# A change to a kernel

A Trainium2 kernel in raw Bass. Each change is traced through the code before it is run; then its result is given, and at the end why.

## The inputs

From the reference program:

~~~python
D_MODEL = 1024
BATCH = 1
SEQ = 1024
DEPTH = 2
CHUNK = 64
D_MIX = D_MODEL
M_HEADS = 4
M_HEAD_DIM = 128
M_WIDTH = M_HEADS * M_HEAD_DIM
CONV_K = 4
A_HEADS = 8
A_KV_HEADS = 2
A_HEAD_DIM = 64
A_WIDTH = A_HEADS * A_HEAD_DIM
A_KV_WIDTH = A_KV_HEADS * A_HEAD_DIM
WINDOW = 128
WIN_CHUNKS = WINDOW // CHUNK
ROPE_THETA = 10000.0
D_FF = 4 * D_MODEL
EPS = 1e-6
SPLIT_SIZES = (M_WIDTH, M_WIDTH, M_WIDTH, M_HEADS, M_HEADS, M_WIDTH, A_WIDTH, A_KV_WIDTH, A_KV_WIDTH)
P_IN = sum(SPLIT_SIZES)
kernel_name = 'hymba_mlstm_swa_block'
_drawn_inputs = setup_inputs
def setup_inputs(seed: int = 0) -> dict:
    key = jax.random.key(seed)
    ks = jax.random.split(key, 16)
    f32 = jnp.float32
    x = jax.random.normal(ks[0], (BATCH, SEQ, D_MODEL), f32)
    norm1_g = 1.0 + 0.02 * jax.random.normal(ks[1], (DEPTH, D_MODEL), f32)
    w_in = jax.random.normal(ks[2], (DEPTH, D_MODEL, P_IN), f32) * D_MODEL ** -0.5
    conv_w = jax.random.normal(ks[3], (DEPTH, CONV_K, 2 * M_WIDTH), f32) * CONV_K ** -0.5
    conv_b = 0.02 * jax.random.normal(ks[4], (DEPTH, 2 * M_WIDTH), f32)
    i_bias = 0.1 * jax.random.normal(ks[5], (DEPTH, M_HEADS), f32)
    f_bias = jnp.broadcast_to(jnp.linspace(3.0, 6.0, M_HEADS, dtype=f32), (DEPTH, M_HEADS)) + 0.1 * jax.random.normal(ks[6], (DEPTH, M_HEADS), f32)
    gate_b = jnp.concatenate([i_bias, f_bias], axis=-1)
    mlstm_norm_g = 1.0 + 0.02 * jax.random.normal(ks[7], (DEPTH, M_WIDTH), f32)
    q_norm_g = 1.0 + 0.02 * jax.random.normal(ks[8], (DEPTH, A_HEAD_DIM), f32)
    k_norm_g = 1.0 + 0.02 * jax.random.normal(ks[9], (DEPTH, A_HEAD_DIM), f32)
    sinks = 0.5 * jax.random.normal(ks[10], (DEPTH, A_HEADS), f32)
    w_out = jax.random.normal(ks[11], (DEPTH, D_MIX, D_MODEL), f32) * D_MIX ** -0.5
    norm2_g = 1.0 + 0.02 * jax.random.normal(ks[12], (DEPTH, D_MODEL), f32)
    w_ff1 = jax.random.normal(ks[13], (DEPTH, D_MODEL, D_FF), f32) * D_MODEL ** -0.5
    w_ff2 = jax.random.normal(ks[14], (DEPTH, D_FF, D_MODEL), f32) * D_FF ** -0.5
    return {'x': x, 'norm1_g': norm1_g, 'w_in': w_in, 'conv_w': conv_w, 'conv_b': conv_b,
            'gate_b': gate_b, 'mlstm_norm_g': mlstm_norm_g, 'q_norm_g': q_norm_g, 'k_norm_g': k_norm_g,
            'sinks': sinks, 'w_out': w_out, 'norm2_g': norm2_g, 'w_ff1': w_ff1, 'w_ff2': w_ff2}
def setup_inputs(seed=0):
    import zlib
    import numpy as np
    out = dict(_drawn_inputs(seed))
    spreads = {}
    factors = {'norm1_g': 3.334,
     'conv_b': 6.906,
     'mlstm_norm_g': 5.852,
     'q_norm_g': 8.0,
     'k_norm_g': 8.0,
     'sinks': 8.0}
    for name, (base, spread) in spreads.items():
        noise = np.random.default_rng([zlib.crc32(name.encode()), seed]).standard_normal(out[name].shape)
        drawn = base * np.exp(spread * noise) if base else spread * noise
        out[name] = __import__('jax').numpy.asarray(drawn.astype(out[name].dtype))
    for name, factor in factors.items():
        out[name] = (out[name] * factor).astype(out[name].dtype)
    return out
~~~

## The kernel

This version passes the check below. Parts that the changes do not touch are left out, as marked.

~~~python
import math
from contextlib import ExitStack
import concourse.bass as bass
from concourse import mybir
F32 = mybir.dt.float32
F32R = mybir.dt.float32r
BF16 = mybir.dt.bfloat16
ALU = mybir.AluOpType
ACT = mybir.ActivationFunctionType
AX = mybir.AxisListType
P = 128
D = 1024
S = 1024
DEPTH = 2
NT = S // P
# ... lines 16 to 31 left out
RING = 4
def trunk_kernel(nc, x, wtoken, wstream, rows, norm_g, cols, rope, consts, selector, out):
    LN_KAPPA = math.log(4.0 * math.sqrt(P))
    es = ExitStack()
    with es:
        def sem(name):
            return es.enter_context(nc.semaphore(name))
# ... lines 39 to 66 left out
        raw = [ring_r(f"raw{s}", [P, 4 * GW], F32) for s in range(RING)]
# ... lines 68 to 73 left out
        whi = [br(f"whi{s}", [P, D], F32R) for s in range(RING)]
        br = Region(ahi1_at)
        wlo = [br(f"wlo{s}", [P, D], F32R) for s in range(RING)]
# ... lines 77 to 199 left out
        ps = es.enter_context(nc.psum_tensor("ps", [P, 8, 512], F32))
# ... lines 201 to 213 left out
        s_raw = [sem(f"s_raw{s}") for s in range(RING)]
        w_hi, w_lo, w_more = sem("w_hi"), sem("w_lo"), sem("w_more")
        s_half, s_mult = sem("s_half"), sem("s_mult")
        n_ss, n_v, n_rs, n_y, n_tr, n_hi, n_lo = [sem(f"n_{n}") for n in ("ss", "v", "rs", "y", "tr", "hi", "lo")]
        s_spill = sem("s_spill")
        a_gN, a_ln, a_logf = [sem(f"a_{n}") for n in ("gN", "ln", "logf")]
        a_b, a_bN, a_aN, a_row, a_rz, a_max = [sem(f"a_{n}") for n in ("b", "bN", "aN", "row", "rz", "max")]
        a_eR, a_neg, a_mn, a_em, a_emN = [sem(f"a_{n}") for n in ("eR", "neg", "mn", "em", "emN")]
        a_done, a_ev = sem("a_done"), sem("a_ev")
        a_out = [sem(f"a_out{b}") for b in range(4)]
        b_zq = [sem(f"b_zq{b}") for b in range(2)]
        b_gt = sem("b_gt")
        b_sq, b_ss, b_rs, b_rc, b_rsn, b_add, b_rq = [sem(f"b_{n}") for n in ("sq", "ss", "rs", "rc", "rsn", "add", "rq")]
        b_v = [sem(f"b_v{b}") for b in range(2)]
        b_one = sem("b_one")
        b_qkt, b_qS, b_kp, b_sc, b_max = [sem(f"b_{n}") for n in ("qkt", "qS", "kp", "sc", "max")]
        b_p, b_es, b_pt, b_pa, b_pd, b_pv, b_den, b_rd, b_ctx, b_ct, b_at = [
            sem(f"b_{n}") for n in ("p", "es", "pt", "pa", "pd", "pv", "den", "rd", "ctx", "ct", "at")]
        b_ao = [sem(f"b_ao{b}") for b in range(2)]
        b_go = [sem(f"b_go{b}") for b in range(2)]
        b_g, b_ev, b_tap, b_cv, b_th, b_si, b_gs, b_pad = [
            sem(f"b_{n}") for n in ("g", "ev", "tap", "cv", "th", "si", "gs", "pad")]
# ... lines 236 to 242 stand in the diff
            sem(f"c_{n}") for n in ("num", "kv", "up", "den", "sq", "rs", "hn")]
        c_ht, c_mix, c_mh, c_ml, c_op, c_x, c_ah, c_al = [sem(f"c_{n}") for n in ("ht", "mix", "mh", "ml", "op", "x", "ah", "al")]
        m1_raw = [sem(f"m1_raw{c}") for c in range(2)]
        m1_sum, m1_hi, m1_lo = [sem(f"m1_{n}") for n in ("sum", "hi", "lo")]
        m2_raw, m2_sum, m2_hi, m2_lo = [sem(f"m2_{n}") for n in ("raw", "sum", "hi", "lo")]
        t_sum, t_hi, t_lo = [sem(f"t_{n}") for n in ("sum", "hi", "lo")]
        f_m, f_m1, f_w, f_rel, f_sq, y_m, y_acc = [sem(n) for n in ("f_m", "f_m1", "f_w", "f_rel", "f_sq", "y_m", "y_acc")]
        y_res = sem("y_res")
        u_sum, u_hi, u_lo, u_hst, u_lst = [sem(f"u_{n}") for n in ("sum", "hi", "lo", "hst", "lst")]
        u_ld = [[sem(f"u_ld{b}{i}") for i in range(2)] for b in range(2)]
        STD = 2
        ORD1, ORDZ = (1, 6, 5, 2, 7, 3, 4), (1, 2, 6, 5, 4, 7, 3)
        POS1, POSZ = {r: i for i, r in enumerate(ORD1)}, {r: i for i, r in enumerate(ORDZ)}
        X = 8
        SLOT = {2: 0, 1: 1, 6: 2, 5: 3, 4: 4, 7: 5, 3: 6, X: 7}
        PLAIN = ((1, 2, 7, 4), (6, 5, 3, X))
# ... lines 259 to 281 left out
        def out_raw(k):
            return rx[k - 4][:] if k in (4, 5) else raw[(1 + k if k < 4 else k - 5) % RING][:, 0:D]
        def out_split(eng, l, k):
            if k in (4, 6):
                eng.wait_ge(w_lo, l * U + (UA + UB + RING + {4: 1, 6: 2}[k]))
# ... lines 287 to 291 left out
        @block.sync
        def _(sp):
            sp.dma_start(ident[:], consts[0]).then_inc(s_const, 16)
            def unit_a(l, n, slot):
                sp.wait_ge(w_lo, l * U + max(n + 1, RING))
                sp.dma_start(raw[slot][:], wtoken[l, n]).then_inc(s_raw[slot], 16)
            def unit(l, n, slot):
                sp.wait_ge(w_lo, l * U + (n + 1))
                k = n - (UA + UB)
                at = n - UA if k < 0 else UB + ROW[k]
                sp.dma_start(raw[slot][:, 0:D], wstream[l, at]).then_inc(s_raw[slot], 16)
            for l in range(DEPTH):
                def load_par(l):
                    sp.dma_start(rowp[:], rows[l].partition_broadcast(P)).then_inc(s_par, 16)
                    sp.dma_start(pcol[:], cols[l]).then_inc(s_par, 16)
                    sp.dma_start(sel[:], selector).then_inc(s_par, 16)
                if l == 0:
# ... lines 309 to 315 stand in the diff
                    sp.dma_start(tri[:], consts[1]).then_inc(s_mask, 16)
                for n in range(RING, UA):
                    unit_a(l, n, n % RING)
                def load_qk(i, a):
                    sp.dma_start(zq[a][:], zD[i, :, ZA:ZA + 640]).then_inc(b_zq[a], 16)
                    sp.dma_start(ropeT[a][:], rope[i]).then_inc(b_zq[a], 16)
                sp.wait_ge(a_done, l * (3 * NT) + 2 * NT)
                for a in range(2):
                    sp.wait_ge(a_out[a], l * 96 + 3 * 16 + 1)
                    load_qk(a, a)
                for p in range(3):
                    unit(l, UA + p, (2 + p) % RING)
                sp.wait_ge(s_spill, l * (32 * NT) + 16 * NT)
                alone(sp)
                sp.wait_ge(a_neg, l + 1)
                alone(sp)
                sp.dma_start(rowD[:, 0].rearrange("t h c -> h t c"), Mneg[:].rearrange("h (t c) -> h t c", c=P)).then_inc(r_st, 16)
                sp.wait_ge(a_eR, l + 1)
                alone(sp)
                sp.dma_start(rowD[:, 1].rearrange("t h c -> h t c"), eRow[:].rearrange("h (t c) -> h t c", c=P)).then_inc(r_st, 16)
# ... lines 336 to 341 left out
                def load_b(j, last):
                    if not last:
# ... lines 344 to 350 left out
                        for k in range(3):
                            s = (2 + k) % RING
                            sp.wait_ge(w_lo, l * U + (j * 3 + k) + (UA + RING + 1))
# ... lines 354 to 358 left out
                    else:
                        for k in range(RING):
                            unit(l, UA + UB + k, (1 + k) % RING)
# ... lines 362 to 382 left out
                sp.wait_ge(r_st, (l + 1) * 32)
# ... lines 384 to 411 left out
                def load_x(i, p, store):
                    sp.wait_ge(c_x, l * (2 * NT) + (i * 2 - 2))
# ... lines 414 to 436 left out
                sp.wait_ge(w_lo, l * U + (UA + UB + RING + 2))
# ... lines 438 to 444 left out
                for t in (NT - 2, NT - 1):
                    sp.wait_ge(c_x, l * (2 * NT) + (t * 2 + 4))
# ... lines 447 to 576 left out
        per_layer = [slotA[s] + slotB[s] + slotC[s] for s in range(RING)]
# ... lines 578 to 581 left out
        def unit_raw(n, more=False):
            _, _, c, w = MORE[n // 2] if more else BLOCK[n // 2]
            return raw[n % RING][:].rearrange("p (k c) -> p k c", c=GW)[:, :, c:c + w]
        def unit_in(n, tensors, more=False):
            g, c, _, w = MORE[n // 2] if more else BLOCK[n // 2]
            return tensors[g][:, n % 2 * 4:n % 2 * 4 + 4, c:c + w]
        def ahead(n):
            return {5: (6, 7)}.get(n, ())
        ahi, alo = (ahi0, ahi1, ahi2), (alo0, alo1, alo2)
        @block.scalar
        def _(act):
            def split_a(l, n):
                for m in ahead(n):
                    landed(act, l, m % RING, m // RING, 0)
                    nc.scalar.copy(unit_in(m, ahi, True), unit_raw(m, True))
                landed(act, l, n % RING, n // RING, 0)
                nc.scalar.copy(unit_in(n, ahi), unit_raw(n)).then_inc(w_hi, 1)
            def more_hi(l):
                for m in (2, 3):
                    landed(act, l, m, 0, 0)
                    e = nc.scalar.copy(unit_in(m, ahi, True), unit_raw(m, True))
                e.then_inc(w_more, 1)
            def split_hi(l, slot, before, use, dst):
                landed(act, l, slot, before, use)
                nc.scalar.copy(dst, raw[slot][:, 0:D]).then_inc(w_hi, 1)
            def square(nb, n):
                t = tile_of(nb, n)
                if nb > 0 and nb % 2 == 0:
                    act.wait_ge(y_acc, y_done(nb // 2 - 1, t % 4 // 2))
                else:
                    act.wait_ge(s_x[t], 16)
                act.wait_ge(n_ss, nb * NT + (n + 1))
                nc.scalar.activation(junk[:], xs[:, t, :], ACT.Square, accum_out=ssA[:, n:n + 1]).then_inc(n_ss, 1)
            def norm_hi(nb, n):
                t = tile_of(nb, n)
                act.wait_ge(n_tr, nb * NT + (n + 1 + 2))
# ... lines 618 to 624 stand in the diff
                def evacuate(g, t):
                    b = t % 4
                    q = g * 2 + t // 4
                    act.wait_ge(a_done, l * (3 * NT) + g * NT + (t + 1))
                    act.wait_ge(a_out[b], (l * 96 + q * 16) + 1)
                    if q > 0 and g < 2:
                        act.wait_ge(a_gN, l * NT + (min(g * NT + t, NT + 3) - 3))
                    nc.scalar.copy(zst[b][:, 0:GC[g]], ps[:, G + t % 2, 0:GC[g]]).then_inc(a_ev, 1)
                    act.wait_ge(a_ev, l * (3 * NT) + g * NT + (t + 1 + 2))
                    act.dma_start(zD[tile_of(l * 2, t) if g == 0 else t, :, G0[g]:G0[g] + GC[g]], zst[b][:, 0:GC[g]]).then_inc(a_out[b], 16)
                def square_qk(a, T, n):
                    act.wait_ge(b_zq[a], n * 32 + 32)
                    if a == 0:
                        act.wait_ge(b_rq, T + 1)
                    else:
                        act.wait_ge(b_ss, T)
                    nc.scalar.activation(rc[:], zq[a][:], ACT.Square).then_inc(b_sq, 1)
# ... lines 642 to 652 stand in the diff
                    if 2 <= t < 6:
                        if t == 2 and l > 0:
                            act.wait_ge(y_m, l * YM)
                        split_a(l, t)
                    if t >= 1:
                        evacuate(0, t - 1)
                evacuate(0, NT - 1)
                act.wait_ge(a_gN, (l + 1) * NT)
                nc.scalar.activation(gab[:].rearrange("p (t h) -> p t h", h=MH), gN[:, :, 4:8], ACT.Abs).then_inc(a_ln, 1)
                act.wait_ge(a_ln, l * 3 + 1)
                nc.scalar.activation(gex[:], gab[:], ACT.Exp, scale=-1.0).then_inc(a_ln, 1)
                act.wait_ge(a_ln, l * 3 + 2)
                nc.scalar.activation(gln[:], gex[:], ACT.Ln, bias=1.0).then_inc(a_ln, 1)
                act.wait_ge(n_y, (l * 2 + 1) * NT)
                act.wait_ge(s_spill, l * (32 * NT) + 16 * NT)
                for t in range(NT):
                    if t < 4:
# ... lines 670 to 682 left out
                def step_b(j, last):
# ... lines 684 to 729 left out
                    def split(k, jj):
                        s = (2 + k) % RING
# ... lines 732 to 757 left out
                def decays(j, p, first):
                    i = j * 2 + p
                    T = l * NT + i
                    act.wait_ge(c_msk, T + 1)
# ... lines 762 to 767 left out
                def att_hi(j, p):
                    T = l * NT + j * 2 + p
                    act.wait_ge(c_in[p], (l * 4 + j) * 32 + 32)
                    act.wait_ge(c_op, T * 2 + 2)
# ... lines 772 to 776 left out
                def split_out(k):
                    if k in (4, 5):
                        act.wait_ge(s_par, l * 80 + 80)
                    else:
                        s = (1 + k if k < 4 else k - 5) % RING
                        landed(act, l, s, slotA[s] + slotB[s], k // 6)
                    nc.scalar.copy(woh[ROW[k]], out_raw(k)).then_inc(w_hi, 1)
# ... lines 784 to 794 left out
                def square_x(j, p):
                    i = j * 2 + p
                    act.wait_ge(c_x, l * (2 * NT) + (i * 2 + 2))
# ... lines 798 to 801 left out
                split_out(2)
                decays(0, 1, False)
                for k in range(3, 8):
                    split_out(k)
                mix_hi(0, 0); att_hi(0, 1)
                squares(0, 1)
                decays(1, 0, False)
                mix_hi(0, 1); att_hi(1, 0); square_x(0, 1)
                def chunk(j, p, jn):
                    decays(jn, 1 - p, False); squares(j, p); att_hi(jn, 1 - p); mix_hi(j, p); square_x(j, p)
                with act.Fori(1, NT // 2 - 1) as j:
                    chunk(j, 0, j); chunk(j, 1, j + 1)
                J = NT // 2 - 1
                chunk(J, 0, J)
                squares(J, 1); mix_hi(J, 1); square_x(J, 1)
                def plain_hi(i, q):
                    act.wait_ge(m1_raw[i], l * (16 * CH) + 32)
# ... lines 819 to 825 stand in the diff
                    r = ORD1[pos]
                    if isinstance(j, int) and j == 1 and c == 0:
                        act.wait_ge(f_m, l * FM + {1: 4, 6: 7, 5: 7, 2: 4, 7: 4, 3: 8, 4: 4}[r])
                    else:
                        act.wait_ge(f_m, made(l, j, c - 1, r))
                    if r in (1, 2, 4):
                        act.wait_ge(m1_raw[c], l * (16 * CH) + (j * 32 + 32))
                    else:
                        act.wait_ge(m1_sum, l * (4 * (CH - STD)) + (j * 8 + (4 * (c - STD) + {5: 1, 6: 2, 7: 3, 3: 4}[r])))
                    nc.scalar.copy(w1s[:, SLOT[r], 0, :], w1_from(r)).then_inc(m1_hi, 1)
                def plain_hidden(i, n, a, th):
                    act.wait_ge(f_m, l * FM + (4 * i + n + 1))
                    u = uf[i][:, {(0, 0): A11, (0, 1): A21, (1, 0): A12, (1, 1): A22}[a, th], :]
                    nc.scalar.activation(u, ps[:, 4 * i + th * 2 + a, :], ACT.Relu).then_inc(f_rel, 1)
                    act.wait_ge(f_rel, l * (4 * CH) + (4 * i + n + 1))
                    nc.scalar.activation(u, u, ACT.Square).then_inc(f_sq, 1)
                def hidden(j, c, n, q, src, f_from, count):
# ... lines 843 to 856 left out
                        if part == 0:
                            act.wait_ge(f_sq, l * (4 * CH) + (j * 8 + (4 * c + 4)))
                        i0, i1 = PARTS[part]
                        nc.scalar.copy(uh[:, i0:i1, :], uf[c % 2][:, i0:i1, :]).then_inc(u_hi, 1)
                    for part in range(2):
                        i0, i1 = PARTS[part]
                        act.wait_ge(u_hi, l * (2 * CH) + (j * 4 + (2 * c + part + 1)))
                        for b in range(2):
                            act.dma_start(uD[j * 2 + c, b, :, i0:i1, 0, :], uh[:, i0:i1, b * 256:b * 256 + 256].bitcast(F32)).then_inc(u_hst, 16)
                def sum_hi(n, t):
                    act.wait_ge(t_sum, l * 11 + (7, 8, 9, 11)[n])
                    if t == 3:
                        nc.scalar.copy(b_at_h[12], hTf[:, 1, 1, 0:4, :]).then_inc(t_hi, 1)
                    else:
                        nc.scalar.copy(t_at[t][:, 0], tf[t][:, 1]).then_inc(t_hi, 1)
                def plainly(t):
                    bank = norm_bank(nb, t)
# ... lines 874 to 888 stand in the diff
                    plain_hidden(0, n, a, hf)
                sum_hi(0, 1); sum_hi(1, 2)
                for n, (a, hf) in enumerate(((0, 1), (1, 1))):
                    plain_hidden(0, n + 2, a, hf)
                sum_hi(2, 4)
                u_his(0, 0)
                w1_hi(1, 0, 0)
                plain_hidden(1, 0, 0, 1); plain_hidden(1, 1, 1, 1)
                w1_hi(1, 0, 1)
                sum_hi(3, 3)
                plain_hidden(1, 2, 0, 0)
                for pos in (2, 3, 4):
                    w1_hi(1, 0, pos)
                def phase_1(j, c):
                    s = c % 2
                    jp, cp = (j - 1, 1) if c == 0 else (j, 0)
                    jn, cn = (j, 1) if c == 0 else (j + 1, 0)
# ... lines 906 to 955 left out
                if l + 1 < DEPTH:
                    for n in range(4):
                        square(l * 2 + 2, n)
                    act.wait_ge(y_m, l * YM + (YM - 7 + 3))
                    split_a(l + 1, 0)
                    norm_hi(l * 2 + 2, 0)
                    split_a(l + 1, 1)
                    more_hi(l + 1)
                    norm_hi(l * 2 + 2, 1)
        @block.gpsimd
        def _(pool):
            pool.sem_inc(w_lo, RING)
            nc.gpsimd.memset(half[:], -0.5).then_inc(s_half, 1)
            pool.wait_ge(s_half, 1)
            def lo(l, n, slot, hi_ap, lo_ap):
                pool.wait_ge(w_hi, l * U + n + 1)
                nc.gpsimd.tensor_tensor(lo_ap, raw[slot][:, 0:D], hi_ap.bitcast(F32), ALU.subtract).then_inc(w_lo, 1)
            def scale(nb, t):
                pool.wait_ge(n_ss, nb * NT + (t + 2))
                alone(pool)
                nc.gpsimd.tensor_scalar(ssA[:, t:t + 1], ssA[:, t:t + 1], 1.0 / D, EPS, ALU.mult, ALU.add).then_inc(n_v, 1)
                pool.wait_ge(n_v, nb * NT + (t + 1))
                nc.gpsimd.tensor_tensor(rsA[:, t:t + 1], ssA[:, t:t + 1], half[:, 0:1], ALU.pow).then_inc(n_rs, 1)
            def more_lo(l):
                pool.wait_ge(w_more, 2 * l + 1)
                for m in (2, 3):
                    e = nc.gpsimd.tensor_tensor(unit_in(m, alo, True), unit_raw(m, True), unit_in(m, ahi, True).bitcast(F32), ALU.subtract)
# ... lines 983 to 992 stand in the diff
                for t in (6, 7):
                    scale(nb, t)
            for l in range(DEPTH):
                def tables(a, T, n):
                    pool.wait_ge(b_zq[a], n * 32 + 32)
                    pool.wait_ge(b_rc, T + 1)
                    for m in range(2):
                        g = rowp[:, m * DH:(m + 1) * DH].rearrange("p (a d) -> p a d", a=2)
                        cosb = ropeT[a][:, 0:32].unsqueeze(1).to_broadcast([P, 2, 32])
                        nc.gpsimd.tensor_tensor(gcs[a][:, m, 0, :].rearrange("p (a d) -> p a d", a=2), g, cosb, ALU.mult)
                        nc.gpsimd.tensor_tensor(gcs[a][:, m, 1, 0:32], rowp[:, m * DH + 32:m * DH + 64], ropeT[a][:, 64:96], ALU.mult)
                        e = nc.gpsimd.tensor_tensor(gcs[a][:, m, 1, 32:64], rowp[:, m * DH:m * DH + 32], ropeT[a][:, 32:64], ALU.mult)
                    e.then_inc(b_gt, 1)
                def swapped(a, T):
                    pool.wait_ge(b_gt, T + 1)
                    pool.wait_ge(b_add, T + 1)
                    for m, c0, nh in ((0, 0, AH), (1, 512, KVH)):
# ... lines 1010 to 1022 left out
                def unit_a(n):
                    pool.wait_ge(w_hi, l * U + (n + 1))
                    for m in ahead(n):
                        nc.gpsimd.tensor_tensor(unit_in(m, alo, True), unit_raw(m, True), unit_in(m, ahi, True).bitcast(F32), ALU.subtract)
                    nc.gpsimd.tensor_tensor(unit_in(n, alo), unit_raw(n), unit_in(n, ahi).bitcast(F32), ALU.subtract).then_inc(w_lo, 1)
# ... lines 1028 to 1035 left out
                for n in range(RING, UA):
# ... lines 1037 to 1059 left out
                def masked(j, p):
                    pool.wait_ge(c_rin[p], (l * 4 + j) * 16 + 16)
                    nc.gpsimd.tensor_tensor(mgB[p], mgB[p], maskf[:].unsqueeze(1).to_broadcast([P, MH, P]), ALU.add).then_inc(c_msk, 1)
                def att_lo(j, p):
                    T = l * NT + (j * 2 + p)
                    pool.wait_ge(c_ah, T + 1)
                    nc.gpsimd.tensor_tensor(mxl[p][:, 0:4, :], att[p][:], mxh[p][:, 0:4, :].bitcast(F32), ALU.subtract).then_inc(c_al, 1)
# ... lines 1067 to 1069 left out
                def lo_out(k):
                    pool.wait_ge(w_hi, l * U + (UA + UB + k + 1))
                    nc.gpsimd.tensor_tensor(wol[ROW[k]], out_raw(k), woh[ROW[k]].bitcast(F32), ALU.subtract).then_inc(w_lo, 1)
# ... lines 1073 to 1079 left out
                def mix_lo(j, p):
                    pool.wait_ge(c_mh, l * NT + (j * 2 + p) + 1)
                    nc.gpsimd.tensor_tensor(mxl[p][:, 4:8, :], mixf[:], mxh[p][:, 4:8, :].bitcast(F32), ALU.subtract).then_inc(c_ml, 1)
# ... lines 1083 to 1104 left out
                def plain_lo(i, q):
                    pool.wait_ge(m1_hi, l * FM + (4 * i + q + 1))
                    s = SLOT[PLAIN[i][q]]
                    nc.gpsimd.tensor_tensor(w1s[:, s, 1, :], w1_plain(i, q), w1s[:, s, 0, :].bitcast(F32), ALU.subtract).then_inc(m1_lo, 1)
                plain_lo(0, 0); plain_lo(0, 1)
                for _ in range(6):
                    pool.sem_inc(w_lo, 1)
                def w1_lo(j, c, pos):
# ... lines 1113 to 1115 left out
                    nc.gpsimd.tensor_tensor(w1s[:, s, 1, :], w1_from(r), w1s[:, s, 0, :].bitcast(F32), ALU.subtract).then_inc(m1_lo, 1)
                def w2_lo(g, r):
                    pool.wait_ge(m2_hi, l * (7 * GR) + (g * 7 + (POS2[r] + 1)))
                    nc.gpsimd.tensor_tensor(w2s[r][:, 1], w2_from(r), w2s[r][:, 0].bitcast(F32), ALU.subtract).then_inc(m2_lo, 1)
# ... lines 1120 to 1135 left out
                if l + 1 < DEPTH:
                    def unit_next(n):
                        pool.wait_ge(w_hi, (l + 1) * U + (n + 1))
                        for m in ahead(n):
                            nc.gpsimd.tensor_tensor(unit_in(m, alo, True), unit_raw(m, True), unit_in(m, ahi, True).bitcast(F32), ALU.subtract)
                        nc.gpsimd.tensor_tensor(unit_in(n, alo), unit_raw(n), unit_in(n, ahi).bitcast(F32), ALU.subtract).then_inc(w_lo, 1)
# ... lines 1142 to 1146 left out
        def _(pe):
            pe.sem_inc(n_tr, 2)
            for s_ in (b_sc, b_pt, b_pv):
                pe.sem_inc(s_, 1)
            pe.sem_inc(c_op, 4)
            def norm_t(nb, t):
# ... lines 1153 to 1156 left out
                elif nb % 2 == 0 and nb > 0 and t == 1:
                    pe.wait_ge(n_lo, nb * NT + 3)
                else:
                    pe.wait_ge(n_lo, nb * NT + (t + 1))
                for k in range(KT):
                    mm = pe.transpose(ps[:, bank + k // 4, (k % 4) * P:(k % 4) * P + P], ybuf[t % 2][:, k * P:(k + 1) * P], ident[:])
                mm.then_inc(n_tr, 1)
# ... lines 1164 to 1172 left out
            for l in range(DEPTH):
                def tile(g, n):
# ... lines 1175 to 1177 left out
                    for k in range(KT):
                        if n == 0 and k == 0:
                            pe.wait_ge(w_lo, l * U + (4 * g + 2 + RING))
# ... lines 1181 to 1190 left out
                for t in range(NT):
# ... lines 1192 to 1195 left out
                    pe.wait_ge(n_lo, l * (2 * NT) + (max(t, 1 if l > 0 else 0) + 1 + 2))
# ... lines 1197 to 1203 left out
                def rows_t():
                    pe.wait_ge(a_aN, l + 1)
                    pe.wait_ge(n_lo, l * (2 * NT) + (NT + 2))
# ... lines 1207 to 1224 left out
                def step_b(j, first, last):
                    T = [l * NT + j * 2, l * NT + (j * 2 + 1)]
                    H = l * 24 + j * 6
                    def big(x):
                        k3 = x // 2
                        s = (2 + k3) % RING
                        if x % 2 == 0:
                            pe.wait_ge(w_lo, l * U + j * 3 + (UA + k3 + 1 + RING))
# ... lines 1233 to 1311 left out
                    mm.then_inc(c_st, 1)
                def keys_t():
                    for h in range(MH):
                        mm = pe.transpose(ps[:, TB + 1, h * P:(h + 1) * P], kTs[:, h, :], ident[:])
                    mm.then_inc(c_kt, 1)
                step_b(0, True, False)
                with pe.Fori(1, MH - 1) as j:
                    step_b(j, False, False)
                step_b(MH - 1, False, True)
                def row(p, n, k):
                    w, m = slice(n * 512, (n + 1) * 512), (k + 4) % KT
                    for a, b in ((mxh, woh), (mxh, wol), (mxl, woh)):
                        mm = pe.matmul(ps[:, G + n, :], a[p][:, m, :], b[k][:, w],
                                       start=(k == 4 and a is mxh and b is woh), stop=(k == 3 and a is mxl), skip_group_check=True)
                    return mm
                def project(T, p, n, att_part, mix_part):
                    if att_part:
# ... lines 1329 to 1341 stand in the diff
                    second = isinstance(j, int) and i == 1
                    if not first:
                        if not second:
                            scores_c(j, p, i, T)
                            project(T - 1, 1 - p, 0, True, False)
                        pe.wait_ge(c_mix, T)
                        keys_t()
                    pe.wait_ge(c_wd, T + 1)
                    pe.wait_ge(c_in[p], (l * 4 + j) * 32 + 32)
                    pe.wait_ge(c_one, l * 3 + (2 if first else 3))
                    if not first:
                        pe.wait_ge(c_up, T)
                        pe.wait_ge(c_hn, T)
                    for h in range(MH):
                        o = (h % 2) * (P + 2)
                        if not first:
                            pe.matmul(ps[:, OB + h // 2, o:o + P + 1], qe[:, h, :], Cst[:, h, 0:P + 1], start=True, stop=False)
                        mm = pe.matmul(ps[:, OB + h // 2, o:o + P + 1], wd[:, h, :], vaug[p][:, h, 0:P + 1], start=first, stop=True)
                    mm.then_inc(c_num, 1)
                    if not first and not second:
                        project(T - 1, 1 - p, 0, False, True)
# ... lines 1363 to 1369 left out
                    if first:
                        scores_c(0, 1, 1, T + 1)
                        pe.wait_ge(c_al, T + 1)
                        pe.wait_ge(c_x, T * 2 + 2)
                        for k in range(4):
                            out_split(pe, l, k)
                            for n in range(2):
                                row(p, n, ROW[k])
                    elif second:
                        pe.wait_ge(c_mh, T)
                        pe.wait_ge(c_ml, T)
                        for k in range(4, 8):
                            out_split(pe, l, k)
                            for n in range(2):
                                mm = row(1 - p, n, ROW[k])
                                if k == 7:
                                    mm.then_inc(c_op, 1)
                    else:
                        project(T - 1, 1 - p, 1, True, True)
                    pe.wait_ge(c_hn, T + 1)
                    pe.wait_ge(c_wd, T + 1)
                    for h in range(MH):
                        mm = pe.transpose(ps[:, TB + 1, h * P:(h + 1) * P], hn[:, h, :], ident[:])
                    mm.then_inc(c_ht, 1)
                step_c(0, 0, True); step_c(0, 1, False)
                step_c(1, 0, False); step_c(1, 1, False)
                with pe.Fori(2, NT // 2) as j:
                    step_c(j, 0, False)
# ... lines 1398 to 1404 stand in the diff
                nb = l * 2 + 1
                def plain(out_ap, i, a, th, c0, n):
                    pairs = []
                    for k in range(KT):
                        s, c = SLOT[PLAIN[i][2 * a + k // 4]], (k % 4) * P
                        pairs.append((w1s[:, s, 0, c:c + P], w1s[:, s, 1, c:c + P], hT[:, th, 0, k, c0:c0 + n], hT[:, th, 1, k, c0:c0 + n]))
                    return three(out_ap, pairs)
                for q in range(4):
                    pe.wait_ge(n_lo, nb * NT + (2 * q + 2 + 2))
                    for a in range(2):
                        if q == 0:
                            pe.wait_ge(m1_lo, l * FM + 2 * (a + 1))
                        c0 = (q % 2) * 256
                        mm = plain(ps[:, (q // 2) * 2 + a, c0:c0 + 256], 0, a, q // 2, c0, 256)
                        if q % 2 == 1:
                            mm.then_inc(f_m, 1)
                        if 6 <= 2 * q + a + 3 < NT:
                            pe.wait_ge(t_sum, l * 11 + 4 * q + 2 * a - 4)
                        if 2 * q + a + 3 in (3, 4):
                            pe.wait_ge(t_cp, l * 2 + (2 * q + a + 1))
# ... lines 1425 to 1505 left out
        def _(dve):
            V = nc.vector
            dve.sem_inc(n_lo, 2)
# ... lines 1509 to 1517 left out
            for s_ in (b_si, b_ev, b_rc, b_den, y_res, c_x):
                dve.sem_inc(s_, 2)
            dve.sem_inc(b_one, 1)
            def scale(nb, n):
                dve.wait_ge(n_rs, nb * NT + (n + 1))
                dve.wait_ge(n_tr, nb * NT + (n + 1))
# ... lines 1524 to 1526 left out
            def norm_lo(nb, n):
                t = tile_of(nb, n)
                bank = norm_bank(nb, n)
                dve.wait_ge(n_hi, nb * NT + (n + 1))
                V.tensor_tensor(hT[:, t // 4, 1, :, (t % 4) * P:(t % 4) * P + P], ps[:, bank:bank + 2, :].rearrange("p b (k c) -> p (b k) c", c=P),
                                hT[:, t // 4, 0, :, (t % 4) * P:(t % 4) * P + P].bitcast(F32), ALU.subtract).then_inc(n_lo, 1)
            for l in range(DEPTH):
# ... lines 1534 to 1543 left out
                                            gcs[a][:, m, 0, :].unsqueeze(1).to_broadcast([P, nh, DH]), ALU.mult)
                    e.then_inc(b_rc, 1)
                    dve.wait_ge(b_rc, T + 3)
                    dve.wait_ge(b_rsn, T + 1)
                    V.tensor_tensor(rc[:], rc[:], rsn[:], ALU.add).then_inc(b_add, 1)
                    dve.wait_ge(b_add, T + 2)
                    dve.wait_ge(b_rs, T * 2 + 2)
                    if not first:
                        dve.wait_ge(b_qkt, T)
                    V.tensor_tensor(rq[:, 0:4].rearrange("p m g d -> p g m d"),
                                    rc[:, 0:512].rearrange("p (g m d) -> p g m d", g=2, d=DH),
                                    rsb[a][:, 0:AH].rearrange("p (g m) -> p g m", g=2).unsqueeze(3).to_broadcast([P, 2, 4, DH]), ALU.mult)
                    V.tensor_tensor(rq[:, 4], rc[:, 512:640].rearrange("p (g d) -> p g d", d=DH),
                                    rsb[a][:, AH:AH + 2].unsqueeze(2).to_broadcast([P, 2, DH]), ALU.mult).then_inc(b_rq, 1)
                def gates(t):
                    dve.wait_ge(a_ev, l * (3 * NT) + (t + 1 + 2))
                    V.tensor_tensor(gN[:, tile_of(l * 2, t), :], zst[t % 4][:, ZG:ZG + 8], rowp[:, 136:144], ALU.add).then_inc(a_gN, 1)
# ... lines 1561 to 1569 stand in the diff
                        dve.wait_ge(s_par, l * 80 + 48)
                        V.tensor_scalar(rowp[:, 0:DH], rowp[:, 0:DH], DH ** -0.5, None, ALU.mult).then_inc(s_mult, 1)
                        V.tensor_scalar(nsink[:], rowp[:, 128:136], -1.0, None, ALU.mult)
                    if t >= (2 if l == 0 else 4):
                        gates(t - 2 if l == 0 else t - 4)
                for t in range(NT - 2 if l == 0 else NT - 4, NT):
                    gates(t)
                dve.wait_ge(a_gN, (l + 1) * NT)
                dve.wait_ge(a_ln, l * 3 + 3)
                V.scalar_tensor_tensor(logf[:].rearrange("p (t h) -> p t h", h=MH), gN[:, :, 4:8], 0.0,
                                       gln[:].rearrange("p (t h) -> p t h", h=MH), ALU.min, ALU.subtract).then_inc(a_logf, 1)
                V.memset(eRow[:], 0.0).then_inc(a_rz, 1)
                V.memset(Minit[:], 0.0).then_inc(a_rz, 1)
                dve.wait_ge(a_b, l + 1)
                V.tensor_copy(bN[:], ps[:, OB + 1, 0:NT * MH]).then_inc(a_bN, 1)
                dve.wait_ge(a_bN, l + 1)
                V.tensor_tensor(aN[:].rearrange("p (t h) -> p t h", h=MH), gN[:, :, 0:4],
                                bN[:].rearrange("p (t h) -> p t h", h=MH), ALU.subtract).then_inc(a_aN, 1)
# ... lines 1588 to 1597 left out
                V.tensor_tensor(eRow[:].rearrange("h (t c) -> h t c", c=P), Minit[:].unsqueeze(2).to_broadcast([MH, NT, P]),
                                Mneg[:].rearrange("h (t c) -> h t c", c=P), ALU.subtract).then_inc(a_max, 1)
# ... lines 1600 to 1602 left out
                V.scalar_tensor_tensor(emN[:], ps[:, OB + 1, 64:64 + NT * MH], LN_KAPPA, bN[:], ALU.add, ALU.subtract).then_inc(a_em, 1)
# ... lines 1604 to 1719 left out
                def lo_out(k):
                    dve.wait_ge(w_hi, l * U + (UA + UB + k + 1))
                    V.tensor_tensor(wol[ROW[k]], out_raw(k), woh[ROW[k]].bitcast(F32), ALU.subtract).then_inc(c_wl, 1)
# ... lines 1723 to 1785 left out
                def residual(l, j, p, n, back):
                    i1 = (j * 2 + p) - back
                    dve.wait_ge(c_op, l * (2 * NT) + (i1 * 2 + (n + 5)))
                    q = (p + back) % 2
                    if q == 0:
                        dve.wait_ge(c_xt[0], (l * 4 + j) * 32 + (32 if p == 1 else 0))
                    else:
                        dve.wait_ge(c_xt[1], (l * 4 + j) * 32)
                    c = slice(n * 512, (n + 1) * 512)
                    V.tensor_tensor(xs[:, i1, c], ps[:, G + n, :], xt[q][:, c], ALU.add).then_inc(c_x, 1)
                step_c(0, 0, True, False)
                step_c(0, 1, False, False)
                step_c(1, 0, False, False)
                step_c(1, 1, False, False)
                with dve.Fori(2, NT // 2 - 1) as j:
                    step_c(j, 0, False, False)
                    step_c(j, 1, False, False)
                step_c(NT // 2 - 1, 0, False, False)
                step_c(NT // 2 - 1, 1, False, True)
                residual(l, NT // 2, 0, 0, 1)
# ... lines 1806 to 1813 stand in the diff
                        dve.wait_ge(s_spill, l * (32 * NT) + 32 * NT)
                    if t >= 4:
                        bank, c = norm_bank(nb, t), (t - 4) * P
                        norm_lo(nb, t)
                        V.tensor_tensor(tf[1][:, 1, :, c:c + P], ps[:, bank, :].rearrange("p (k c) -> p k c", c=P), tf[1][:, 0, :, c:c + P], ALU.subtract).then_inc(t_sum, 1)
                        if t + 2 < NT:
                            scale(nb, t + 2)
                        dve.wait_ge(t_sum, l * 11 + (2 * t - 7))
                        V.tensor_tensor(tf[2][:, 1, :, c:c + P], ps[:, bank + 1, :].rearrange("p (k c) -> p k c", c=P), tf[1][:, 1, :, c:c + P], ALU.subtract).then_inc(t_sum, 1)
                    else:
                        norm_lo(nb, t)
                        scale(nb, t + 2)
                SUB = ALU.subtract
                def u_sum_n(j, c, i):
                    n = l * (4 * CH) + (j * 8 + 4 * c)
                    u = uf[c % 2]
                    if i == 0:
# ... lines 1831 to 1835 left out
                    out_, a, b, op = ((1, A21, A22, ALU.add), (A21, A11, A21, ALU.subtract), (2, 1, A11, ALU.subtract), (3, A12, 2, ALU.subtract))[i]
# ... lines 1837 to 1840 left out
                def u_los(j, c, part):
# ... lines 1842 to 1846 left out
                    V.tensor_tensor(u.bitcast(F32R), u, uh[:, i0:i1, :].bitcast(F32), ALU.subtract).then_inc(u_lo, 1)
                def w1_sums(j, c):
# ... lines 1849 to 1853 left out
                    V.tensor_tensor(sS[:, 1, :], sS[:, 0, :], a11, ALU.subtract).then_inc(m1_sum, 1)
                    V.tensor_tensor(a21, a11, a21, ALU.subtract).then_inc(m1_sum, 1)
                    dve.wait_ge(m1_sum, n + 2)
                    V.tensor_tensor(sS[:, 2, :], a12, sS[:, 1, :], ALU.subtract).then_inc(m1_sum, 1)
# ... lines 1858 to 1915 left out
                def w2_sum(g, n):
# ... lines 1917 to 1922 left out
                    V.tensor_tensor(out_, a, b, ALU.subtract).then_inc(m2_sum, 1)
# ... lines 1924 to 1999 left out
                for n, r in enumerate(ORD2):
                    add(7, 1, r, False)
                    if l + 1 < DEPTH:
# ... lines 2003 to 2005 left out
                        if n == 3:
                            norm_lo(nb, 0)
                            scale(nb, 2)
                        if n == 5:
                            norm_lo(nb, 1)
# ... lines 2011 to 2057 left out
~~~

## The check

Each version is built for the chip and then run in the instruction-level simulator with its race detector on. The run must end, and the outputs must be finite and agree with the reference within bounds. A version can fail by a data race, a semaphore race, a deadlock, NaN or inf, wrong values, a read of memory that it has not written, or a refusal by the build. The simulator fills memory that was never written with NaN and refuses most reads of bytes that still belong to an earlier tile.

## Change 1, to the kernel above

~~~diff
--- before.py
+++ after.py
@@ -236,7 +236,7 @@
         c_in = [sem(f"c_in{b}") for b in range(2)]
         c_xt = [sem(f"c_xt{b}") for b in range(2)]
         c_one, c_wl = sem("c_one"), sem("c_wl")
-        r_st, c_msk, t_cp = sem("r_st"), sem("c_msk"), sem("t_cp")
+        r_st, c_msk, t_cp, c_ap = sem("r_st"), sem("c_msk"), sem("t_cp"), sem("c_ap")
         c_rin = [sem(f"c_rin{b}") for b in range(2)]
         c_st, c_kt, c_ks, c_p, c_wd, c_kw, c_scl = [sem(f"c_{n}") for n in ("st", "kt", "ks", "p", "wd", "kw", "scl")]
         c_num, c_kv, c_up, c_den, c_sq, c_rs, c_hn = [
@@ -309,7 +309,7 @@
                     sp.dma_start(gB[:], norm_g[l, 0].partition_broadcast(P)).then_inc(s_gain, 16)
                     for n in range(4):
                         unit_a(l, n, n)
-                    for t in range(3, NT):
+                    for t in range(2, NT):
                         sp.dma_start(xs[:, t, :], x_t[t]).then_inc(s_x[t], 16)
                     load_par(l)
                     sp.dma_start(maskf[:], consts[2]).then_inc(s_mask, 16)
@@ -618,7 +618,7 @@
                 bank = norm_bank(nb, n)
                 nc.scalar.copy(hT[:, t // 4, 0, :, (t % 4) * P:(t % 4) * P + P],
                                ps[:, bank:bank + 2, :].rearrange("p b (k c) -> p (b k) c", c=P)).then_inc(n_hi, 1)
-            for t in range(3):
+            for t in range(2):
                 act.dma_start(xs[:, t, :], x_t[t]).then_inc(s_x[t], 16)
             act.sem_inc(s_spill, 16 * NT)
             for l in range(DEPTH):
@@ -642,11 +642,12 @@
                 if l == 0:
                     square(l * 2, 0); square(l * 2, 1)
                     split_a(l, 0)
-                    square(l * 2, 2)
+                    norm_hi(l * 2, 0)
                     split_a(l, 1)
                     more_hi(l)
+                    square(l * 2, 2)
                 for t in range(NT):
-                    if l == 0 or t >= 2:
+                    if t >= (1 if l == 0 else 2):
                         norm_hi(l * 2, t)
                     if t + 3 < NT and (l == 0 or t >= 1):
                         square(l * 2, t + 3)
@@ -819,7 +820,7 @@
                     nc.scalar.copy(w1s[:, SLOT[PLAIN[i][q]], 0, :], w1_plain(i, q)).then_inc(m1_hi, 1)
                 act.wait_ge(c_kv, (l + 1) * NT)
                 plain_hi(0, 0); plain_hi(0, 1)
-                act.wait_ge(n_tr, (l * 2 + 1) * NT + (2 + 2))
+                act.wait_ge(c_ap, l + 1)
                 norm_hi(l * 2 + 1, 0); norm_hi(l * 2 + 1, 1)
                 nb = l * 2 + 1
                 def w1_hi(j, c, pos):
@@ -874,15 +875,18 @@
                     act.wait_ge(n_tr, nb * NT + (t + 1 + 2))
                     nc.scalar.copy(tf[1][:, 0, :, t * P:(t + 1) * P], ps[:, bank, :].rearrange("p (k c) -> p k c", c=P))
                     return nc.scalar.copy(b21[:, :, t * P:(t + 1) * P], ps[:, bank + 1, :].rearrange("p (k c) -> p k c", c=P))
+                act.wait_ge(c_op, l * (2 * NT) + (2 * NT + 4))
+                plain_hi(0, 2); plain_hi(0, 3)
                 act.wait_ge(n_lo, nb * NT + (2 + 2))
+                act.wait_ge(c_x, l * (2 * NT) + (2 * NT + 2))
                 for t in range(2):
                     plainly(t).then_inc(t_cp, 1)
-                plain_hi(0, 2); plain_hi(0, 3)
-                square(nb, NT - 1)
                 for t in range(2, NT):
                     if t < 4:
                         plainly(t)
                     norm_hi(nb, t)
+                    if t == 3:
+                        square(nb, NT - 1)
                     if t >= 4:
                         plain_hi(1, t - 4)
                 for n, (a, hf) in enumerate(((0, 0), (1, 0))):
@@ -983,10 +987,10 @@
                 e.then_inc(w_more, 1)
             def scales_and_units(nb, unit, more):
                 scale(nb, 0); scale(nb, 1)
-                unit(0); unit(1)
                 more(0)
                 for t in (2, 3, 4):
                     scale(nb, t)
+                pool.wait_ge(w_lo, RING + 2)
                 unit(2)
                 scale(nb, 5)
                 unit(3)
@@ -1329,13 +1333,14 @@
                         pe.wait_ge(c_al, T + 1)
                         pe.wait_ge(c_x, T * 2 + (n + 1))
                         for k in range(4, KT):
-                            row(p, n, k)
+                            mm = row(p, n, k)
                     if mix_part:
                         pe.wait_ge(c_mh, T + 1)
                         pe.wait_ge(c_ml, T + 1)
                         for k in range(4):
                             mm = row(p, n, k)
                         mm.then_inc(c_op, 1)
+                    return mm
                 def step_c(j, p, first):
                     i = j * 2 + p
                     T = l * NT + i
@@ -1398,7 +1403,7 @@
                     step_c(j, 1, False)
                 project(l * NT + (NT - 1), 1, 0, True, True)
                 norm_t(l * 2 + 1, 0)
-                project(l * NT + (NT - 1), 1, 1, True, False)
+                project(l * NT + (NT - 1), 1, 1, True, False).then_inc(c_ap, 1)
                 norm_t(l * 2 + 1, 1)
                 project(l * NT + (NT - 1), 1, 1, False, True)
                 norm_t(l * 2 + 1, 2)
@@ -1561,9 +1566,15 @@
                 if l == 0:
                     scale(l * 2, 0)
                     scale(l * 2, 1)
+                    dve.wait_ge(w_hi, 1)
+                    V.tensor_tensor(unit_in(0, alo), unit_raw(0), unit_in(0, ahi).bitcast(F32), ALU.subtract).then_inc(w_lo, 1)
                 for t in range(NT):
                     if l == 0 or t >= 2:
                         norm_lo(l * 2, t)
+                        if l == 0 and t == 0:
+                            dve.wait_ge(w_hi, 2)
+                            dve.wait_ge(w_lo, RING + 1)
+                            V.tensor_tensor(unit_in(1, alo), unit_raw(1), unit_in(1, ahi).bitcast(F32), ALU.subtract).then_inc(w_lo, 1)
                         if t + 2 < NT:
                             scale(l * 2, t + 2)
                     if t == (1 if l == 0 else 3):
@@ -1806,8 +1817,8 @@
                 nb = l * 2 + 1
                 scale(nb, 2)
                 norm_lo(nb, 0)
+                norm_lo(nb, 1)
                 residual(l, NT // 2, 0, 1, 1)
-                norm_lo(nb, 1)
                 scale(nb, 3)
                 for t in range(2, NT):
                     if t == 4:
~~~

### Trace

1. Hunks in order.
- Semaphores: `c_ap` is new.
- SP: x tiles 2..7 now load here. ACT: loads only tiles 0 and 1.
- ACT, layer 0 start: `norm_hi(0)` moves between `split_a` 0 and 1, `square(2)` goes after `more_hi`, and the loop's `norm_hi` starts at t=1.
- ACT, end of mixing: the wait on `n_tr` becomes `c_ap >= l + 1`.
- ACT, MLP start: a `c_op` wait, then `plain_hi(0,2)` and `(0,3)`, then the old `n_lo` wait, a new `c_x` wait and `plainly`. `square(nb, 7)` moves to t=3.
- Pool: `unit(0)` and `unit(1)` are gone, and a wait `w_lo >= RING + 2` stands before `unit(2)`.
- PE: `project` returns `mm`, and the attention part of the last n=1 projection increments `c_ap`.
- DVE: two subtractions write `alo` for units 0 and 1 and increment `w_lo`. At the MLP start `norm_lo(nb, 1)` precedes the last residual.

2. x tiles. `range(2)` on ACT and `range(2, NT)` on SP cover 0..7 once, so each `s_x[t]` gets 16. `square(2)` waits `s_x[2] >= 16`. SP reaches that load after `unit_a` 0..3, which need only `w_lo >= 4`, supplied by Pool's `sem_inc(w_lo, RING)`.

3. Can `w_lo` be met by the wrong increments now that two engines raise it? Pool gives 4. DVE's first increment needs `w_hi >= 1`, which needs raw[0] landed, which needs SP past `w_lo >= 4`; so 4 precedes 5. DVE unit 1 waits `w_lo >= RING + 1` = 5 and makes 6. Pool waits 6, then makes 7 with unit 2. The values rise in unit order. SP's unit 4 (raw[0]) waits 5, which is the read of raw[0] by DVE unit 0. SP's unit 5 (raw[1]) waits 6, DVE unit 1. PE's `tile(0, ...)` waits `2 + RING` = 6, both units. Every printed threshold keeps its old meaning.

4. Are the new DVE instructions legal and fed? `unit_in`, `unit_raw`, `ahi` and `alo` are defined in the kernel body before the DVE block. Inputs and output are full-partition 4-byte SBUF operands, so both inputs start in the same quadrant. raw[n] was seen landed by ACT before `w_hi`, and `ahi` is written by the very copy that raises `w_hi`: 1 for unit 0, 2 for unit 1. No unwritten bytes are read.

5. Does the start of layer 0 hang?
- ACT: square 0 and 1 (`n_ss` 2, 3), `split_a(0)`, then `norm_hi(0)` needing `n_tr >= 3`.
- That needs PE `norm_t(0)`, fed by DVE `scale(0)`, fed by Pool `scale(0)` at `n_ss >= 2`. DVE does both scales before its `w_hi` wait.
- DVE unit 0 needs only `split_a(0)`. `norm_lo(0)` needs `norm_hi(0)`. DVE unit 1 needs `split_a(1)`, which follows without a DVE wait.
- Pool: `more(0)` needs `more_hi`, then `scale(2)` needs `n_ss` 4 from `square(2)`, which follows `more_hi`. `scale(3)` needs the square at t=0, `scale(4)` the one at t=1, issued before `evacuate(0, 0)`.
- That evacuation needs PE tile 0, hence `w_lo` 6, already reached by DVE before its `scale(2)`.
- Middle trip t=2: ACT does `norm_hi(2)`, `square(5)`, `split_a(2)`; Pool unit 2 needs `w_hi` 3, then `scale(5)`. Last trips t=6, 7 keep their old order.
The chain has no cycle.

6. Does layer 1 lose units 0 and 1? The helper calls `more(0)` with the constant 0, so it serves layer 0; `unit_next` is the form for layer l+1. Its calls are left out, as are those of `scales_and_units`. The printed lines give no sign of a layer-1 use. In layer 1 the ACT loop still begins `norm_hi` at t=2, and tiles 0 and 1 were done at the end of layer 0.

7. `c_ap`. With `att_part` alone, `mm` is now the last row's last matmul, so the returned object exists and one increment per layer gives `l + 1`. The old wait, `n_tr` at nb*8+4, implied that attention part because PE issues it before `norm_t(1)`; it implied nothing about the mix part after it. The Trainium skill's TensorE page says matmuls complete in program order, so `c_ap` implies the same reads finished. `norm_hi(1)` still waits `n_tr` nb*8+4 itself, and `norm_hi(0)` waits nb*8+3. Could `norm_t(1)` overwrite what `norm_hi(0)` reads? Its printed wait, nb*8+2, never included `norm_lo(0)`, which reads tile 0's banks, so tiles 0 and 1 must use different banks.

8. The DVE swap. `norm_lo(nb, 1)` used to complete after the residual for n=1, so `n_lo >= nb*8+4` implied that `xs[:, 7]` was finished and bank G+1 was read. Who relied on it?
- ACT `plainly` and `square(nb, 7)`: now preceded by `c_x >= l*16 + 18`. With 2 preset and 16 per layer, that is exactly the last residual.
- PE, q=0: it waits `n_lo` nb*8+4 and writes banks 0 (a=0) and 1 (a=1). G is not printed. With G=0, bank 0 was read by residual n=0, which precedes both `norm_lo` calls. Bank 1 is the suspect, since the read by residual n=1 is no longer implied. Between a=0 and a=1 PE executes `pe.wait_ge(t_cp, l * 2 + 1)`, because 2q+a+3 is 3. ACT raises that after `plainly(0)`, which follows the `c_x` wait. Bank 1 is therefore ordered.
- PE `norm_t(2)`: the printed fallback waits nb*8+3, `norm_lo(0)`, which preceded the residual before as well; a special branch may be in the lines left out.

9. Can `norm_lo(1)` write bytes that the unfinished mix part still reads? It writes the 512-byte stripe beside the one of `norm_lo(0)` in every 2 KiB row of hT. Each operand half of the mix part is 2 KiB contiguous, so one lying wholly within the rows that `norm_lo(0)` writes would already meet its stripe, and `norm_lo(0)` runs before `c_op` in the old order too. An overlap at an edge cannot be judged without the map.

10. `plain_hi(0,2)` and `(0,3)` now write w1s slots 5 and 4 before the `c_x` wait, and Pool follows. `c_op >= l*16 + 20` (4 preset plus 16 per layer) covers all projections, so weights and mix operands are free. The `xt[1]` read by residual n=1 is not covered; whether it shares bytes with those slots is in lines left out.

11. Hang at the MLP start? `c_op` needs the mix part, behind `norm_t(1)`, whose scale precedes this point. DVE `norm_lo(0)` and `(1)` need ACT's two `norm_hi`, both before ACT's `c_op` wait. The residual needs `c_op`, and then ACT gets `c_x`. `square(nb, 7)` at t=3 needs `norm_t(3)`, which PE issues after a=0, with `m1_lo` at 2 and `t_cp` at 1. DVE's `scale(nb, 7)` comes at t=5. Even if Pool put scale 7 before `plain_lo(0,2)`, `norm_t(3)` precedes PE's wait for `m1_lo` 4, so nothing closes a loop.

12. Weighing. No printed line yields a fault. The riskiest new access is PE's write of bank 1 beside DVE's last residual, closed by the `t_cp` wait through the new `c_x` wait. What stays open is the unseen memory map for w1s slots 4 and 5 against `xt[1]`; if it fails, a data race is the likeliest form. The forecast is a pass.

Verdict before the run: it passes the check (chance of passing: 80 in 100).

### Result

The version passed the check.

## Why change 1 passed

A near version failed with a data race:

~~~text
PsumBankConflict: PSUM bank conflict (core 0): Activation READ(ps) and the earlier DVE READ(ps) both use PSUM bank 4, partitions 0-31, and nothing orders them: the earlier instruction is DVE instruction #420 and engine Activation is only synchronized with DVE instructions through #417.
Prior Instruction I-15090 : DVE TensorTensor wait:S[n_hi]>=9 out=[dt.float32r@hT_56_set+4096:[[16384, 128], [512, 8], [1, 128]]] in=[dt.float32@ps_set+2048:[[4096, 128], [1, 1024]], dt.float32@hT_56_set:[[16384, 128], [512, 8], [1, 128]]] op=AluOpType.subtract  update:S[n_lo]++1
[cut]
~~~

From that version to this one:

~~~diff
--- before.py
+++ after.py
@@ -878,12 +878,13 @@
                 act.wait_ge(c_op, l * (2 * NT) + (2 * NT + 4))
                 plain_hi(0, 2); plain_hi(0, 3)
+                act.wait_ge(n_lo, nb * NT + (2 + 2))
+                act.wait_ge(c_x, l * (2 * NT) + (2 * NT + 2))
                 for t in range(2):
                     plainly(t).then_inc(t_cp, 1)
                 for t in range(2, NT):
-                    norm_hi(nb, t)
                     if t < 4:
                         plainly(t)
-                    if t == 2:
-                        act.wait_ge(c_x, l * (2 * NT) + (2 * NT + 2))
+                    norm_hi(nb, t)
+                    if t == 3:
                         square(nb, NT - 1)
                     if t >= 4:
~~~

The easiest place to break is ACT's `plainly(0)` and `plainly(1)`. They read again the PSUM banks that DVE's `norm_lo` reads. The rule is in the message and on the skill's PSUM page: two engines on one bank and quadrant must be ordered, reads against reads included.

The direct guard is `act.wait_ge(n_lo, nb * NT + (2 + 2))`. At l = 0 it asks for 12: the 2 preset, 8 from the first norm, and both `norm_lo(1, 0)` and `norm_lo(1, 1)`. The `c_x` wait after it also covers them, because DVE issues the last residual after both.

The near version has neither wait there; its `c_x` wait comes only at t == 2, after `plainly(0)` and `plainly(1)`. Its message names a DVE TensorTensor with `wait:S[n_hi]>=9`, writing `hT_56_set+4096` from `ps_set+2048`. That is `norm_lo(1, 0)`, reading banks 4 and 5. The Activation read is likely the first copy of `plainly(0)`. ACT was synchronized only through DVE #417, and the reader is #420.

For tiles 2 and 3 the order inside the loop protects. `plainly(t)` now precedes `norm_hi(nb, t)`, whose `n_hi` releases `norm_lo(nb, t)`. The near version had them reversed; whether that alone conflicts was not run.

The wait `c_x >= l*16 + 18` replaces the cover that the residual lost when `norm_lo(nb, 1)` moved ahead of it.

On a chip. No chip run of this version is shown, and a pass in the simulator leaves that open.

The trace in hindsight. The forecast was right. Step 8 did most: it recounted `c_x` 18 and closed bank 1 through `t_cp`. No step asked whether `plainly` shares a bank with a running `norm_lo`, the near version's fault, nor why `plainly(t)` precedes `norm_hi(nb, t)` for tiles 2 and 3.

Step 9 is false in "in every 2 KiB row of hT": the message's output pattern, `[512, 8]` in a 16384-element partition row, touches 8 of 32 such rows.

Step 7 inferred the separate banks of tiles 0 and 1. Step 8 assumed G=0. Steps 6, 9 and 10 rested on left-out calls and the memory map. The pass settles steps 9 and 10 for the simulator: no race on `xt[1]` or hT was reported.

To carry over. When a change reorders a second engine's PSUM reads beside another engine's reads of the same tile, check that a semaphore orders each pair by bank and quadrant, reads against reads included, and recount which completion each wait still implies.
